# A change to a kernel

A Trainium2 kernel in raw Bass. Each change is traced through the code before it is run; then its result is given, and at the end why.

## The inputs

From the reference program:

~~~python
D_MODEL = 1024
BATCH = 1
SEQ = 256
DEPTH = 2
CTX_LEN = 256
GRID_W = 64
EPS = 1e-6
A_HEADS = 4
A_QK = 128
A_V = 256
A_WIDTH = A_HEADS * A_V
A_CHUNK = 64
F_BIAS_LO = 3.0
F_BIAS_HI = 6.0
B_HEADS = 8
B_QK = 64
B_V = 128
B_WIDTH = B_HEADS * B_V
B_QBLOCK = 128
ROPE_AXIS_DIM = B_QK // 2
ROPE_THETA = 10000.0
C_GROUPS = 4
C_GROUP_DIM = 256
C_WIDTH = C_GROUPS * C_GROUP_DIM
N_BRANCH = 3
COL_SIZES = (
    A_HEADS * A_QK, A_HEADS * A_QK, A_WIDTH, 4 * A_HEADS, A_WIDTH, A_WIDTH,
    B_HEADS * 2 * B_QK, B_HEADS * 2 * B_QK, B_WIDTH, B_WIDTH,
    C_WIDTH, C_WIDTH,
    N_BRANCH * D_MODEL,
)
D_IN = 2 * A_HEADS * A_QK + 3 * A_WIDTH + 4 * A_HEADS + 4 * B_HEADS * B_QK + 2 * B_WIDTH + 2 * C_WIDTH + N_BRANCH * D_MODEL
HEAD_DIM = 64
MEM_LEN = 256
Q_BLOCK = 128
NEG = -1e30
A_HEADS_2 = 8
A_KV_HEADS = 2
B_KV_HEADS = 2
B_WINDOW = 128
C_HEADS = 8
C_Q_RANK = 256
C_KV_RANK = 128
C_NOPE = 64
C_ROPE = 32
C_V = 64
D_HEADS = 8
D_WIN_R = 8
D_WIN_C = 16
X_HEADS = 4
def setup_inputs(seed=0):
    out = dict(first_inputs(seed))
    for name, value in second_inputs(seed + 1).items():
        if name != "x":
            out[name + "_2"] = value
    return out
def setup_inputs(seed=0):
    import zlib
    import numpy as np
    out = dict(_drawn_inputs(seed))
    spreads = {}
    factors = {'norm_w': 7.103,
     'a_norm_w': 8.0,
     'q_norm_w': 8.0,
     'k_norm_w': 8.0,
     'lambda_q1': 6.69,
     'lambda_k1': 5.162,
     'lambda_q2': 5.05,
     'lambda_k2': 6.487,
     'subln_w': 8.0,
     'g_mix_2': 3.146,
     'g_qa_2': 8.0,
     'g_ka_2': 8.0,
     'sink_b_2': 64.0,
     'g_cq_2': 8.0,
     'g_ckv_2': 8.0,
     'rpb_d_2': 4.803,
     'g_xq_2': 7.324,
     'g_mem_2': 4.435,
     'g_ffn_2': 3.16}
    for name, (base, spread) in spreads.items():
        noise = np.random.default_rng([zlib.crc32(name.encode()), seed]).standard_normal(out[name].shape)
        drawn = base * np.exp(spread * noise) if base else spread * noise
        out[name] = jnp.asarray(drawn.astype(out[name].dtype))
    for name, factor in factors.items():
        out[name] = (out[name] * factor).astype(out[name].dtype)
    return out
~~~

## The kernel

This version passes the check below. Parts that the changes do not touch are left out, as marked.

~~~python
import math
from contextlib import ExitStack
import numpy as np
import concourse.bass as bass
from concourse import mybir
F32 = mybir.dt.float32
F32R = mybir.dt.float32r
I32 = mybir.dt.int32
ALU = mybir.AluOpType
ACT = mybir.ActivationFunctionType
AX = mybir.AxisListType.X
EPS = 1e-6
# ... lines 13 to 22 left out
    def add(tag, parts, k0=0, kn=8, kind="conv"):
# ... lines 24 to 158 left out
def program(nc, wpk, xin, memt, vec, tabs, tabs2, rpb, out):
    units = plan_units()
    place, seen_tags = {}, {}
    for u, (tag, kind, *_) in enumerate(units):
# ... lines 163 to 169 left out
    words = [kn * sum(len(p[2]) for p in parts) for _, _, _, kn, parts in units]
    ctx = ExitStack()
    with ctx:
# ... lines 173 to 176 left out
        PS = ctx.enter_context(nc.psum_tensor("PS", [128, 8, 512], F32))
# ... lines 178 to 203 left out
        dve_step = signal("dve_step")
# ... lines 205 to 215 left out
        ident, o1024, o64, o128, o256, one = (tab(n) for n in (128, 1, 2, 1, 4, 4))
# ... lines 217 to 221 left out
        rope2d, rope1d, ropec, winm = (tab(512).rearrange("p (t c) -> p t c", t=2) for _ in range(4))
# ... lines 223 to 232 left out
        def bank(b):
            return PS[:, b]
# ... lines 235 to 274 left out
        Y2, _, GA, GB = (hy(2048 * i, 8, 256) for i in range(4))
# ... lines 276 to 383 left out
        csq, ksq = tm(1024, [2, 256]), tm(768, [1, 256])
        QD, KD, VD, QC, KC, VC_ = tm(7168, [4, 256]), tm(8192, [4, 256]), tm(9216, [2, 512]), tm(2560, [8, 256]), tm(5120, [8, 256]), tm(0, [2, 8, 64])
        def g_of(j):
            return tm(5120 + 512 * (j % 4), [2, 256])
        def gu_bank(j):
            return (j + 2) % 4
        def x_keys(l, h):
            return xk[:, h] if l == 0 else X[:, h, 0:256]
        def x_values(l, h, kb):
            return xv[:, kb, 128 * h:128 * h + 128] if l == 0 else X[:, 4 + 2 * kb + h // 2, 128 * (h % 2):128 * (h % 2) + 128]
        def s_bank(stage, h):
            return (2, 3, 6, 7)[h % 4]
        def y_bank(stage, h):
            if stage[0] == "x":
                return bank(h % 2)
            return bank(h // 2 % 2)
        def outputs_of(stage, p):
            return (2 * p, 2 * p + 1) if stage[0] == "x" else (p,)
        def last_head(stage, i):
            return i if stage[0] == "x" else 2 * i + 1
        y_sb, den_sb = tm(1024, [2, 256]), wtab[:].rearrange("p (a q) -> p a q", a=2)
        def head_rc(h, qt):
            return colS[:, 8 * (h % 4) + 6 + qt:8 * (h % 4) + 7 + qt]
        def stage_of(l):
            return (("ab", "cd")[l], 0)
        def tensor_program(P):
            free = {}
            def mm(o, l, r, start=True, stop=True):
                return P.x.matmul(o, l, r, start=start, stop=stop)
# ... lines 413 to 418 stand in the diff
                return mm(o, ll, rh, False, stop)
            def weights(u):
                P.wait_ge(lo_split, u)
                return unit_view(wh[:, slot(u)], u), unit_view(wl[:, slot(u)], u)
            def proj_t(o, u, c0, m, hl, ready, k0, kn, t0, n, *events, start=True, stop=True):
                w, v = weights(u)
                for k in range(kn):
                    if ready:
                        P.wait_ge(*ready(k0 + k))
                    t = mm3(o, w[:, k, c0:c0 + m], v[:, k, c0:c0 + m], hl[0][:, k0 + k, t0:t0 + n],
                            hl[1][:, k0 + k, t0:t0 + n], start and k == 0, stop and k == kn - 1)
                t.then_inc(*projected.mark(*events))
            def proj_k(o, u, hl, ready, kn, tt0, *events):
                w, v = weights(u)
                for k in range(kn):
                    if ready:
                        P.wait_ge(*ready(k))
                    t = mm3(o, hl[0][:, k, tt0:tt0 + 128], hl[1][:, k, tt0:tt0 + 128], w[:, k, 0:256], v[:, k, 0:256],
                            k == 0, k == kn - 1)
                t.then_inc(*projected.mark(*events))
            def sums(b, sqs, n, ocol, g, at_, *events):
                for i in range(n // 128):
                    for k, sq in enumerate(sqs):
                        t = mm(bank(b)[:, at_ + g * i:at_ + g * i + g], sq[:, 128 * i:128 * i + 128], ocol,
                               k == 0, k == len(sqs) - 1)
                t.then_inc(*pe_step.mark(*events))
            def spread(b, y, n, g, at_, *events):
                m = 128 // g
                for i in range(n // 128):
                    c = y[:, at_ + g * i:at_ + g * i + g]
                    for q in range(g):
                        t = mm(bank(b)[m * q:m * q + m, 128 * i:128 * i + 128], c[:, q:q + 1].to_broadcast([128, m]), ident)
                t.then_inc(*pe_step.mark(*events))
            def ada_unit(q):
# ... lines 453 to 466 left out
                for k in range(8):
                    j = 32 * (k % 4)
                    t = mm(bank(ada_bank(q))[j:j + 32, 0:256], scv[:, k], w[:, k, 0:256], k < 4, k >= 4)
                t.then_inc(*pe_step.mark(("ada_row", q), ("unit", u)))
            def ada_turn(q):
# ... lines 472 to 478 left out
                for h in range(2):
                    t = mm(bank(3 if q < 8 else 6)[:, 2 * h:2 * h + 2], rows[:, 256 * (q % 2) + 128 * h:256 * (q % 2) + 128 * h + 128], sel)
                t.then_inc(*pe_step.mark(("ada_turned", q)))
            def lam(l):
# ... lines 483 to 485 left out
                mm(bank(6)[:, 0:2], one[0:64, 0:1].to_broadcast([64, 128]), small[0:64, 0:2]).then_inc(*pe_step.mark(("lam", l)))
            def rstd_sums(l):
# ... lines 488 to 491 left out
                else:
                    for k in (0, 7):
                        if k:
                            P.wait_ge(act_step, ("square", 1, 7))
                        for i in range(4):
                            t = mm(bank(2 + i)[:, 0:1], squares[1][k][:, 128 * i:128 * i + 128], o1024[:, 0:1], k == 0, k == 7)
# ... lines 498 to 502 left out
                u = place["mem_k", j]
                w, v = unit_view(wh[:, slot(u)], u), unit_view(wl[:, slot(u)], u)
                for c in range(2):
                    for k in range(8):
                        P.wait_ge(dve_step, ("head_low", k))
                        P.wait_ge(lo_split, (u, 0) if k < cut_of(u) // 256 else u)
                        t = mm3(bank(j)[:, 256 * c:256 * c + 256], w[:, k, 128 * c:128 * c + 128], v[:, k, 128 * c:128 * c + 128],
                                MEM_HL[0][:, k], MEM_HL[1][:, k], k == 0, k == 7)
                    t.then_inc(*projected.mark(("mem_k", j), *([("unit", u)] if c else [])))
            def head_sums():
                P.wait_ge(act_step, ("mem_square", 7))
                P.wait_ge(dve_step, ("mem_squared", 6))
                sums(4, [mem_sqs[0], mem_sqs[7]], 256, o1024[:, 0:1], 1, 0, "mem_sums")
            def head_spread():
                P.wait_ge(dve_step, "mem_root")
                spread(4, colS[:, 60:62], 256, 1, 0, "mem_spread")
            def head_values(j):
                u = place["mem_v", j]
                P.wait_ge(dve_step, ("mem_k", j))
                for i in range(2):
                    proj_k(bank(j)[:, 256 * i:256 * i + 256], u, MEM_HL, None, 8, 128 * i, ("mem_v", j), *([("unit", u)] if i else []))
            def branch_a(l):
                t0, N = lay(l)
                i0 = t0 // 128
                ready = h_ready(l)
                def chunk(o, u, c0, k, a, n, *events):
                    w, v = weights(u)
                    P.wait_ge(*ready(k))
                    t = mm3(o, w[:, k, c0:c0 + 128], v[:, k, c0:c0 + 128], H[0][:, k, a:a + n], H[1][:, k, a:a + n], k == 0, k == 7)
                    if k == 7:
# ... lines 533 to 538 stand in the diff
                        if k == lag and l == 0:
                            P.wait_ge(act_step, ("mem_v", 1))
                        if k >= lag:
                            chunk(bank(0)[:, 0:N], uq, 0, k - lag, t0, N, ("a_q", l, 0))
                            chunk(bank(1), uq, 128, k - lag, 0, 512, ("a_k", l, 0), ("unit", uq))
                def qk_unit(h):
                    u = place["a_qk", 4 * l + h]
                    P.wait_ge(dve_step, ("a_z", l, h - 1, 0))
                    proj_t(bank(0)[:, 0:N], u, 0, 128, H, ready, 0, 8, t0, N, ("a_q", l, h))
                    P.wait_ge(dve_step, ("a_z", l, h - 1, 1))
                    proj_t(bank(1), u, 128, 128, H, ready, 0, 8, 0, 512, ("a_k", l, h), ("unit", u))
                def v_half(h, b):
                    u = place["a_v", 4 * l + h]
                    P.wait_ge(act_step, (("a_q", "a_k")[b], l, h))
                    for i in range(2):
                        proj_k(bank(b)[:, 256 * i:256 * i + 256], u, H, ready, 8, 128 * (2 * b + i), ("a_v", l, h, b),
                               *([("unit", u)] if b else []))
# ... lines 556 to 561 stand in the diff
                for d in range(2):
                    for j in range(4):
                        for q, src in enumerate((a_c[d], a_m[d])):
                            t = P.x.transpose(bank(7 - d)[:, 16 * q + 4 * j:16 * q + 4 * j + 4], src[:, 128 * j:128 * j + 128],
                                              ident[dirs[d], dirs[d]])
                t.then_inc(*pe_step.mark(("a_cols", l)))
                def o_gate(h):
                    u = place["a_o", 4 * l + h]
                    for c in range(2):
                        P.wait_ge(act_step, ("a_v", l, h, c))
                        proj_t(bank(c)[:, 0:N], u, 128 * c, 128, H, ready, 0, 8, t0, N, ("a_o", l, h, c), *([("unit", u)] if c else []))
                o_gate(0)
                for h in range(4):
                    if h:
                        P.wait_ge(dve_step, ("a_h", l, h - 1, 3))
                    for d in range(2):
                        t = mm(bank(2 + d)[:, t0:512], ident[dirs[d], 32 * d + h:32 * d + h + 1].to_broadcast([4, 128]), a_r[d][:, t0:512])
                    t.then_inc(*pe_step.mark(("a_pick", l, h)))
                    P.wait_ge(act_step, ("a_k", l, h))
                    if h:
                        P.wait_ge(dve_step, ("a_y", l, h - 1, 1))
                    else:
                        P.wait_ge(act_step, ("a_cm", l))
                    for j in range(4):
                        lo = a_lo(j, t0)
                        mm(bank(4 + j)[:, lo:512], a_qk[:, 1, 128 * j:128 * j + 128], a_qk[:, 0, lo:512]).then_inc(
                            *pe_step.mark(("a_s", l, h, j)))
                    if h:
                        o_gate(h)
                    u = place["a_z", 4 * l + h]
# ... lines 592 to 597 left out
                    for i in range(i0, 4):
                        if i - i0 == 3:
                            P.wait_ge(dve_step, ("a_h", l, h, i0))
                        for d in range(2):
                            js = a_keys[d][i]
                            for j in js:
                                t = mm(a_banks(l, i)[:, d, 0:257], a_dirs[d][:, j, 128 * i:128 * i + 128], a_v[:, j], j == js[0], j == js[-1])
# ... lines 605 to 664 left out
            def merge_b(l):
                t0, N = lay(l)
                base = B_BASE[l]
                def modulation(j):
                    if (q := ada_at(l, "b", j)) is not None:
                        ada_unit(q)
                        ada_turn(q - 1)
                def value(u, j, ks):
                    w, v = weights(u)
                    c = 128 * (j % 2)
                    if ks[0] == 0:
                        P.wait_ge(dve_step, ("m_value", l, "b", j - 2)) if j >= 2 else P.wait_ge(act_step, ("b_exp", l, *B_ALL[l][-1]))
                    for k in ks:
                        P.wait_ge(dve_step, ("YB", l, "b", k))
                        t = mm3(bank(2 + j % 2)[:, 0:N], w[:, k, c:c + 128], v[:, k, c:c + 128], YB[0][:, k, t0:512], YB[1][:, k, t0:512],
                                k == 0, k == 7)
                    if ks[-1] == 7:
                        t.then_inc(*projected.mark(("m_value", l, "b", j), *([("unit", u)] if c else [])))
                for j in range(8):
                    u = place["m_b", 8 * l + j // 2]
                    slot_b(l, base + j)
                    if j >= 2:
                        P.wait_ge(act_step, ("m_gate", l, "b", j - 2))
                    elif l == 0:
                        P.wait_ge(dve_step, ("b_z", l, 3, j))
                    else:
                        P.wait_ge(*((dve_step, ("b_z", l, 3, 1)) if j == 0 else (act_step, ("b_v", l, 3, 1))))
                    proj_t(bank(j % 2)[:, 0:N], u, 128 * (j % 2), 128, H, h_ready(l), 0, 8, t0, N, ("m_gate", l, "b", j),
                           *([("unit", u)] if j % 2 else []))
                    if j % 2:
                        modulation(j // 2)
                u = place["m_b", 8 * l + 4]
# ... lines 697 to 703 stand in the diff
                for j in range(2, 8):
                    u = place["m_b", 8 * l + 4 + j // 2]
                    value(u, j, range(8))
                    if j % 2:
                        modulation(4 + j // 2)
            def slot_b(l, n):
                t0, N = lay(l)
                if pg := B_OUT[l].get(n):
                    P.wait_ge(dve_step, ("b_yo", l, *pg))
                    P.wait_ge(*free[6])
                    for i in range(4):
                        t = turned(bank(6)[:, 128 * i:128 * i + 128], b_yt[b_group(l, *pg) % 2][:, i])
                    t.then_inc(*pe_step.mark(("b_yt", l, *pg)))
                    free[6] = dve_step, b_out(l, *pg)[1][0]
                if pj := B_SCORES[l].get(n):
                    a, t_, nk = b_tile(l, pj[1])
                    P.wait_ge(act_step, ("b_qk", l, pj[0], a))
                    if before := b_prev(l, *pj):
                        P.wait_ge(act_step, ("b_exp", l, *before))
                    else:
                        P.wait_ge(dve_step, ("m_value", l, "a", 7))
                    for m in range(2):
                        t = mm(bank(2 + m)[:, 0:nk], b_qt[a][64 * m:64 * m + 64, 0, 128 * t_:128 * t_ + 128],
                               b_qt[a][64 * m:64 * m + 64, 1, 0:nk])
                    t.then_inc(*pe_step.mark(("b_s", l, *pj)))
                if pj := B_TURNS[l].get(n):
                    a, t_, nk = b_tile(l, pj[1])
                    P.wait_ge(dve_step, ("b_w", l, *pj))
                    if before := b_prev(l, *pj):
# ... lines 733 to 736 left out
                if pj := B_VALUES[l].get(n):
# ... lines 738 to 743 left out
                    for kb in range(nk // 128):
                        t = mm(bank(5)[:, 128 * i:128 * i + 128], b_wt[pj[1] % 2][:, 128 * kb:128 * kb + 128], b_v[pj[0] % 2][:, kb, a],
                               kb == 0, kb == nk // 128 - 1)
                    t.then_inc(*pe_step.mark(("b_pv", l, *pj)))
            def branch_b(l):
# ... lines 749 to 754 left out
                if l == 0:
                    for t_ in range(2):
                        for c, cols in enumerate((ident, perm1)):
                            mm(bank(6)[:, 128 * c + 64 * t_:128 * c + 64 * t_ + 64], rope1[0:64, c, 128 * t_:128 * t_ + 128],
                               by_half(cols[0:64, 0:64]))
                for c in range(2):
                    t = mm(bank(6)[:, 256 + 64 * c:320 + 64 * c], vcol(("qnw", "knw")[c] + str(l))[0:64].to_broadcast([64, 128]),
                           by_half(ident[0:64, 0:64]))
# ... lines 763 to 798 left out
            def branch_c(l):
# ... lines 800 to 803 left out
                def output(g):
                    P.wait_ge(act_step, ("c_uc", l, g, 0))
                    P.wait_ge(dve_step, ("c_uc", l, g, 1))
                    for kc in range(2):
# ... lines 808 to 810 left out
                        for s in seqs:
                            for a, z, col in ((0, 129, 0), (129, 256, 256)):
                                for c in range(2):
                                    t = mm(bank(6 + kc)[:, 256 * s + a:256 * s + z], CS[:, c, col + 128 * kc:col + 128 * kc + 128],
                                           c_uc[:, c, s, a:z], c == 0, c == 1)
                        t.then_inc(*pe_step.mark(("c_f2", l, g, kc)))
                for g in range(4):
# ... lines 818 to 825 left out
                        if c in seqs:
                            P.wait_ge(act_step, ("c_u", l, g, c))
                        elif g == 0:
                            P.wait_ge(act_step, ("m_gate", l, "b", 6))
                        else:
                            P.wait_ge(act_step, ("c_z", l, g - 1, 0))
                        proj_t(bank(c)[:, 0:N], u, 128 * c, 128, H, ready, 0, 8, t0, N, ("c_z", l, g, c), *([("unit", u)] if c else []))
                    if g:
                        output(g - 1)
                    P.wait_ge(act_step, ("c_u", l, g, 1))
                    for c in range(2):
                        if g:
                            P.wait_ge(dve_step if c else act_step, ("c_uc", l, g - 1, c))
                        else:
                            P.wait_ge(dve_step, ("m_value", l, "b", 6 + c))
                        for s in seqs:
                            for t_ in range(2):
                                t = mm(bank(2 + c)[:, 256 * s:256 * s + 256], c_u[:, 2 * s + t_, 128 * c:128 * c + 128], CS[:, t_, 512:768],
                                       t_ == 0, t_ == 1)
                        t.then_inc(*pe_step.mark(("c_f1", l, g, c)))
                return output
            def project_out(l):
                t0, N = lay(l)
                for j in range(4):
                    u = place["w_out", 4 * l + j]
                    for h in range(2):
                        P.wait_ge(dve_step, ("X", l, 2 * j + h - 2)) if j else P.wait_ge(act_step, ("m_gate", l, "c", 6 + h))
                        proj_t(bank(h)[:, 0:N], u, 128 * h, 128, H, lambda k: (dve_step, ("merged", l, k)), 0, 8, t0, N,
                               ("w_out", l, 2 * j + h), *([("unit", u)] if h else []))
# ... lines 855 to 861 stand in the diff
                P.wait_ge(dve_step, ("squared", name, 6))
                if name == "gmix0":
                    P.wait_ge(dve_step, ("mem", 7))
                sums(6, [sqs[0], sqs[7]], 256, o1024[:, 0:1], 1, 0, (name, "sums"))
            def norm_spread(name):
                P.wait_ge(dve_step, (name, "root"))
                spread(6, inv, 256, 1, 0, (name, "spread"))
            def normed(name):
                return lambda k: (dve_step, (name, k))
            def mem(k):
                return dve_step, ("mem_low", k)
            def two(u, b, hl, ready, event):
                for c in range(2):
                    proj_t(bank(b)[:, 256 * c:256 * c + 256], u, 128 * c, 128, hl, ready, 0, 8, 0, 256, event, *([("unit", u)] if c else []))
            def twok(u, b, hl, ready, event):
                for i in range(2):
                    proj_k(bank(b)[:, 256 * i:256 * i + 256], u, hl, ready, 8, 128 * i, event, *([("unit", u)] if i else []))
            def resid(stage, tag, n_units, kn, cols, first_free):
                l = stage[1]
                for j in range(n_units):
                    u = place[tag, j + (n_units * l if tag == "x_o" else 0)]
                    for i in range(cols // 256):
                        b = i % 2 if cols > 256 else j % 2
                        x = (cols // 256) * j + i
                        P.wait_ge(*first_free(b)) if x < 2 else P.wait_ge(dve_step, (stage, "x", x - 2))
                        for c in range(2):
                            proj_t(bank(b)[:, 256 * c:256 * c + 256], u, 256 * i + 128 * c, 128, Y2, lambda k: (dve_step, (stage, "y", k)),
                                   0, kn, 0, 256, (stage, "x", x), *([("unit", u)] if c and i == cols // 256 - 1 else []))
            def heads(stage, n_heads, qf, kf, vf, ofun, first_s, first_t, ofree, need, between=None):
                def scores(s):
                    for h in (2 * s, 2 * s + 1):
                        need(h)
                        P.wait_ge(*freed(stage, h - 4)) if s >= 2 else first_s(h)
                    for qt in range(2):
                        for h in (2 * s, 2 * s + 1):
                            t = mm(v2(s_bank(stage, h))[:, qt], qf(h, qt), kf(h))
                            if qt:
                                t.then_inc(*pe_step.mark((stage, "s", h)))
                def denominators(p):
                    for h in (2 * p, 2 * p + 1):
                        P.wait_ge(dve_step, (stage, "rc", h))
                        ofree(h)
                    for qt in range(2):
                        for h in (2 * p, 2 * p + 1):
                            m = ofun(h).shape[0]
                            o = 0 if m == 128 else 64 * (h % 2)
                            t = mm(y_bank(stage, h)[o:o + m, 256 + 128 * qt:384 + 128 * qt], head_rc(h, qt).to_broadcast([128, m]), ident)
                            if qt:
                                t.then_inc(*pe_step.mark((stage, "den", h)))
                scores(0)
# ... lines 912 to 917 stand in the diff
                        denominators(s - 2)
                        for h in (2 * s - 4, 2 * s - 3):
                            P.wait_ge(act_step, (stage, "wt", h))
                        for kb in range(2):
                            for h in (2 * s - 4, 2 * s - 3):
                                t = mm(ofun(h), vf(h, kb), SMT[:, h % 2, kb], kb == 0, kb == 1)
                                if kb:
                                    t.then_inc(*pe_step.mark((stage, "pv", h)))
                    if 1 <= s <= n_heads // 2:
                        for h in (2 * s - 2, 2 * s - 1):
                            P.wait_ge(act_step, (stage, "exp", h))
                            P.wait_ge(act_step, (stage, "wt", h - 2)) if s >= 2 else first_t(h)
                            for kb in range(2):
                                for qt in range(2):
                                    t = turned(bank(4 + h % 2)[:, 256 * kb + 128 * qt:256 * kb + 128 * qt + 128],
                                               SM[h % 4][:, qt, 128 * kb:128 * kb + 128])
                            t.then_inc(*pe_step.mark((stage, "wt", h)))
            def memory(i, half, b):
                tag, j = ("x_k", "x_v")[i // 2], i % 2
                u = place[tag, j]
                if tag == "x_k":
                    proj_t(bank(b)[:, 256 * half:256 * half + 256], u, 128 * half, 128, M2, mem, 0, 8, 0, 256, (tag, 0, j),
                           *([("unit", u)] if half else []))
                else:
                    proj_k(bank(b)[:, 256 * half:256 * half + 256], u, M2, mem, 8, 128 * half, (tag, 0, j),
                           *([("unit", u)] if half else []))
            def rope(key, src, n, perm, m, b, after):
                P.wait_ge(*after)
                for i in range(n):
                    t = mm(bank(b)[0:m, 256 * i:256 * i + 256], perm[0:m, 0:m], src[0:m, i])
                t.then_inc(*pe_step.mark((key, "rot")))
            def self_attention():
                hm = normed("gmix0")
                P.wait_ge(consts_in, "second")
                u = place["ab_k", 0]
                P.wait_ge(act_step, ("x_k", 0, 0))
                two(u, 0, GA, hm, "ab_k")
                u = place["ab_v", 0]
                P.wait_ge(act_step, ("x_k", 0, 1))
                twok(u, 1, GA, hm, "ab_v")
                P.wait_ge(act_step, "ab_ksq")
                P.wait_ge(act_step, ("rs", "gmix0"))
                sums(6, [sqk], 256, b_ocol, 2, 0, "ab_k0_sums")
                for i in range(4):
                    kind, j = divmod(i, 2)
                    u = place["ab_q", i]
                    if i >= 2:
                        P.wait_ge(dve_step, ("ab_q", i - 2))
                    elif i == 0:
                        P.wait_ge(dve_step, "ab_k")
                    else:
                        P.wait_ge(act_step, "ab_v")
                    for c in range(2):
# ... lines 971 to 982 stand in the diff
                            P.wait_ge(act_step, ("ab_qsq", 1))
                            P.wait_ge(dve_step, ("ab_q_norm", 0))
                            sums(6, [tm(512, [512])], 512, b_ocol, 2, 0, ("ab_q_sums", 1))
                    if i == 1:
                        P.wait_ge(act_step, ("ab_qsq", 0))
                        sums(6, [tm(0, [512])], 512, b_ocol, 2, 0, ("ab_q_sums", 0))
                    if i == 2:
                        rope("ab_q0", tm(2560, [2, 256]), 2, perm2, 128, 4, (dve_step, ("ab_q_norm", 0)))
                P.wait_ge(dve_step, ("ab_q_root", 1))
                spread(6, colS[:, 40:48], 512, 2, 0, ("ab_q_spread", 1))
                for half in range(2):
                    memory(2, half, 2)
                P.wait_ge(dve_step, "ab_k0_rope")
                rope("ab_q1", tm(3072, [2, 256]), 2, perm2, 128, 7, (dve_step, ("ab_q_norm", 1)))
                P.wait_ge(dve_step, "ab_k1_rope")
                rope("ab_q2", tm(3584, [2, 256]), 2, perm2, 128, 5, (dve_step, ("ab_q", 2)))
                P.wait_ge(dve_step, "ab_q0_rope")
                rope("ab_q3", tm(4096, [2, 256]), 2, perm2, 128, 4, (dve_step, ("ab_q", 3)))
                for half in range(2):
                    memory(3, half, 3)
                def qf(h, qt):
                    p, o = h % 8, 64 * (h % 2)
                    return (Q, QB)[h // 8][o:o + 64, p // 2, 128 * qt:128 * qt + 128]
                def kf(h):
                    return K[64 * (h % 2):64 * (h % 2) + 64, h // 8]
                def vf(h, kb):
                    o = 128 * (h // 8) + 64 * (h % 2)
                    return VV[:, kb, o:o + 64]
                def ofun(h):
                    return y_bank(("ab", 0), h)[64 * (h % 2):64 * (h % 2) + 64, 0:256]
                def ofree(h):
                    P.wait_ge(dve_step, (("ab", 0), "o", h // 2 - 2) if h >= 4 else ("ab_q", 3))
                def need(h):
                    P.wait_ge(dve_step, "ab_q1_rope" if h < 8 else "ab_q3_rope")
                    P.wait_ge(act_step, "ab_v")
                heads(("ab", 0), 16, qf, kf, vf, ofun,
                      lambda h: P.wait_ge(*((act_step, ("x_v", 0, h)) if h < 2 else (dve_step, ("ab_q", 3)))),
                      lambda h: P.wait_ge(dve_step, ("ab_q3_rope", "ab_q2_rope")[h]), ofree, need)
                resid(("ab", 0), "ab_out", 4, 8, 256, lambda b: (dve_step, (("ab", 0), "o", 6 + b)))
            def latent_attention():
# ... lines 1023 to 1033 stand in the diff
                for k in range(8):
                    for n_, (a_, b_) in enumerate(((w, GB[0]), (w, GB[1]), (v, GB[0]))):
                        t = mm(bank(0)[0:32, 0:256], a_[:, k, 128:160], b_[:, k, 0:256], k == 0 and n_ == 0, k == 7 and n_ == 2)
                t.then_inc(*projected.mark("kr", ("unit", u)))
                P.wait_ge(act_step, "cq_sq")
                P.wait_ge(act_step, ("rs", "gmix1"))
                sums(6, [csq[:, 0], csq[:, 1]], 256, o256[:, 0:1], 1, 0, "cq_sums")
                for i in range(4):
                    kind, j = divmod(i, 2)
                    u = place[("d_q", "d_k")[kind], j]
                    if i >= 2:
                        P.wait_ge(dve_step, ("d_qk", i - 2))
                    else:
                        P.wait_ge(dve_step, ("kr", "ckv_raw")[j])
                    two(u, j, GB, hm, ("d_qk", i))
                    if i == 0:
                        P.wait_ge(dve_step, "cq_root")
                        spread(6, colS[:, 40:42], 256, 1, 0, "cq_spread")
                    if i == 1:
                        P.wait_ge(dve_step, "kr")
                        mm(bank(7)[64:96, 0:256], permc[64:96, 64:96], kr[64:96, 0]).then_inc(*pe_step.mark("kr_rot"))
                        P.wait_ge(dve_step, "cq_norm")
                        P.wait_ge(act_step, "ckv_sq")
                        sums(6, [ksq[:, 0]], 256, o128[:, 0:1], 1, 0, "ckv_sums")
                    if i == 2:
                        P.wait_ge(dve_step, "ckv_root")
                        spread(6, colS[:, 40:42], 256, 1, 0, "ckv_spread")
                for j in range(2):
                    u = place["d_v", j]
                    P.wait_ge(dve_step, ("d_qk", 2 + j))
                    twok(u, j, GB, hm, ("d_v", j))
                u = place["uq", 0]
                P.wait_ge(dve_step, "cq")
                for h in range(8):
                    b = h // 2 % 2
                    P.wait_ge(act_step, ("qc", h // 2 - 2) if h >= 4 else ("d_v", b))
                    proj_t(bank(b)[0:96, 256 * (h % 2):256 * (h % 2) + 256], u, 96 * h, 96, CQ, None, 0, 2, 0, 256, ("qc", h // 2),
                           *([("unit", u)] if h == 7 else []))
                    if h in (3, 5, 7):
                        i = h // 2 - 1
                        if i == 2:
                            P.wait_ge(dve_step, "qc0_rope")
                        rope(f"qc{i}", QC[:, 2 * i:2 * i + 2], 2, permc, 96, 6 + (i + 0) % 2, (act_step, ("qc", i)))
                u = place["ukv", 0]
                P.wait_ge(dve_step, "ckv")
# ... lines 1079 to 1084 stand in the diff
                    proj_t(bank(b)[0:64, 256 * (h % 2):256 * (h % 2) + 256], u, 128 * h, 64, CKV, None, 0, 1, 0, 256, ("kc", h // 2))
                w, v = weights(u)
                for i in range(2):
                    wv = lambda z: z[:, 0].rearrange("p (h c) -> p h c", c=128)[:, :, 64:128]
                    P.wait_ge(act_step, ("kc", 2 + i))
                    for n_, (a_, b_) in enumerate(((CKV[0], w), (CKV[0], v), (CKV[1], w))):
                        t = mm(bank(i), a_[:, 0, 128 * i:128 * i + 128], wv(b_), n_ == 0, n_ == 2)
                    t.then_inc(*projected.mark(("vc", i), *([("unit", u)] if i else [])))
                def qf(h, qt):
                    o = 64 * (h % 2)
                    return QC[0:96, h, 128 * qt:128 * qt + 128] if h < 8 else QD[o:o + 64, h % 8 // 2, 128 * qt:128 * qt + 128]
                def kf(h):
                    o = 64 * (h % 2)
                    return KC[0:96, h] if h < 8 else KD[o:o + 64, h % 8 // 2]
                def vf(h, kb):
                    return VC_[:, kb, h] if h < 8 else VD[:, kb, 64 * (h % 8):64 * (h % 8) + 64]
                def ofun(h):
                    return y_bank(("cd", 0), h)[64 * (h % 2):64 * (h % 2) + 64, 0:256]
                def ofree(h):
                    P.wait_ge(dve_step, (("cd", 0), "o", h // 2 - 2)) if h >= 4 else P.wait_ge(act_step, ("vc", h // 2))
                def need(h):
                    if h < 8:
                        P.wait_ge(act_step, "kc")
                        P.wait_ge(act_step, ("vc", 1))
                        P.wait_ge(dve_step, "qc3_rope")
                heads(("cd", 0), 16, qf, kf, vf, ofun, lambda h: None, lambda h: None, ofree, need)
                resid(("cd", 0), "cd_out", 4, 8, 256, lambda b: (dve_step, (("cd", 0), "o", 6 + b)))
            def freed(stage, h):
                masked = stage[0] in ("ab", "cd") and h >= 8
                return (dve_step, (stage, "masked", h)) if masked else (act_step, (stage, "exp", h))
            def second_block(l):
# ... lines 1116 to 1122 left out
                        else:
                            norm_spread("gmix0")
                    self_attention()
                else:
                    latent_attention()
                for j in range(2):
                    u = place["x_q", 2 * l + j]
                    P.wait_ge(dve_step, (stage_of(l), "x", 2 + j))
                    two(u, j, GA, normed(f"gxq{l}"), ("xq", l, j))
                    if j == 0:
                        norm_sums(f"gxq{l}")
                def need(h):
                    P.wait_ge(act_step, ("xq", l, 1))
                    if l:
                        P.wait_ge(mem_in, "projected")
                    if h >= 2:
                        P.wait_ge(dve_step, (f"gxq{l}", "root"))
                def ofree(h):
                    if h >= 2:
                        P.wait_ge(dve_step, (("x", l), "o", h - 2))
                heads(("x", l), 4, lambda h, qt: Q[:, h, 128 * qt:128 * qt + 128], lambda h: x_keys(l, h),
                      lambda h, kb: x_values(l, h, kb), lambda h: bank(h % 2)[:, 0:256],
                      lambda h: None, lambda h: None, ofree, need)
                resid(("x", l), "x_o", 2, 4, 512, lambda b: (dve_step, (("x", l), "o", 2 + b)))
                for j in range(22):
                    u = place["gu", 22 * l + j]
                    if j >= 4:
                        P.wait_ge(dve_step, ("gu_in", l, j - 4))
                    elif j < 2:
# ... lines 1152 to 1157 stand in the diff
                    if j == 1:
                        norm_spread(f"gffn{l}")
                for j in range(8):
                    for i in range(2):
                        u = place["dn", 16 * l + 2 * j + i]
                        if i == 0:
                            P.wait_ge(dve_step, ("dn", l, j - 2) if j >= 2 else ("gu_in", l, 18 + j))
                        proj_t(bank(j % 2)[:, 0:256], u, 0, 128, MID, lambda k: (pool_step, ("mid", l, k)), 11 * i, 11, 0, 256,
                               ("dn", l, j, i), ("unit", u), start=i == 0, stop=i == 1)
            P.wait_ge(consts_in, "first")
            P.wait_ge(pool_step, "constants")
# ... lines 1169 to 1174 stand in the diff
            rstd_sums(0)
            head_spread()
# ... lines 1177 to 1183 stand in the diff
                    ada_turn(q - 1)
                if q == 1:
                    rstd_spread(0)
            ada_turn(NADA - 1)
            head_values(1)
            for l in range(2):
                branch_a(l)
                merge(l, "a", lambda h: outputs_turned(l, h))
                branch_b(l)
                merge_b(l)
                merge(l, "c", branch_c(l))
                project_out(l)
            for l in range(2):
                second_block(l)
            norm_sums("gfin")
            norm_spread("gfin")
        def scalar_program(A):
            def act(o, i, f, *events, **kw):
                return A.x.activation(o, i, f, **kw).then_inc(*act_step.mark(*events))
            def convert(u):
                if u is None:
                    return
                n, c, s, r = words[u], cut_of(u), slot(u), ring_slot(u)
                A.wait_ge(raw_in[r], u)
                if (before := unit_before(u)) is not None:
                    A.wait_ge(projected, ("unit", before))
                A.x.activation(wh[:, s, 0:c], raw[:, r, 0:c], ACT.Copy).then_inc(*hi_split.mark((u, 0)))
                A.x.activation(wh[:, s, c:n], raw[:, r, c:n], ACT.Copy).then_inc(*hi_split.mark((u, 1)))
            def high(u, part):
# ... lines 1213 to 1597 left out
            def self_attention():
# ... lines 1599 to 1615 left out
                heads(("ab", 0), 16, lambda h: h >= 8, lambda h, qt: 0.125,
                      lambda h: (h % 8) // 2 + 4 * (h % 2) if h >= 8 else None, lambda h: None)
                resid_units("ab_out", 0, 4, ("ab", 0), "gxq0")
# ... lines 1619 to 1627 left out
            def latent_attention():
# ... lines 1629 to 1663 left out
                heads(("cd", 0), 16, lambda h: h >= 8, lambda h, qt: 96.0 ** -0.5 if h < 8 else 0.125, lambda h: None, None)
                resid_units("cd_out", 0, 4, ("cd", 0), "gxq1")
# ... lines 1666 to 1745 left out
        def vector_program(D):
# ... lines 1747 to 2296 left out
            def self_attention():
# ... lines 2298 to 2340 left out
                heads(("ab", 0), 16, lambda h: 0.125, lambda h: winm if h >= 8 else None,
                      lambda h: (h % 8) // 2 + 4 * (h % 2) if h >= 8 else None)
                resid(("ab", 0), "ab_out", 0, 4, 256, "gxq0")
            def latent_attention():
# ... lines 2345 to 2398 left out
                heads(("cd", 0), 16, lambda h: 96.0 ** -0.5 if h < 8 else 0.125,
                      lambda h: BB[:, :, h % 8].rearrange("p q r k -> p q (r k)") if h >= 8 else None, lambda h: None)
                resid(("cd", 0), "cd_out", 0, 4, 256, "gxq1")
            def second_block(l):
# ... lines 2403 to 2428 left out
                def scaled(j):
# ... lines 2430 to 2433 left out
                    tt(g_of(j), v2(gu_bank(j)), rs2x2, ALU.mult, ("gu_in", l, j))
# ... lines 2435 to 2464 left out
            D.x.reduce_sum(sel, ident.rearrange("p (j c) -> p c j", j=4)[:, 0:2], AX).then_inc(*dve_step.mark("sel"))
# ... lines 2466 to 2621 left out
        def sync_program(S):
# ... lines 2623 to 2651 left out
            S.x.dma_start(ident, tabs[:, 0:128]).then_inc(*consts_in.mark("first", by=16))
# ... lines 2653 to 2695 left out
        for _ in range(2):
# ... lines 2697 to 2704 left out
        def _(e):
            sync_program(Lane(e, True))
        @block.tensor
        def _(e):
            tensor_program(Lane(e, True))
        @block.scalar
        def _(e):
            scalar_program(Lane(e, True))
        @block.vector
        def _(e):
            vector_program(Lane(e, True))
        @block.gpsimd
        def _(e):
# ... lines 2718 to 2839 left out
~~~

## The check

Each version is built for the chip and then run in the instruction-level simulator with its race detector on. The run must end, and the outputs must be finite and agree with the reference within bounds. A version can fail by a data race, a semaphore race, a deadlock, NaN or inf, wrong values, a read of memory that it has not written, or a refusal by the build. The simulator fills memory that was never written with NaN and refuses most reads of bytes that still belong to an earlier tile.

## Change 1, to the kernel above

~~~diff
--- before.py
+++ after.py
@@ -413,6 +413,9 @@
             def turned(o, i):
                 p = i.shape[0]
                 return P.x.transpose(o, i, ident[0:p, 0:p])
+            def keep(n, o):
+                for _ in range(n):
+                    mm(o, ident, ident)
             def mm3(o, lh, ll, rh, rl, start, stop):
                 mm(o, lh, rh, start, False)
                 mm(o, lh, rl, False, False)
@@ -533,6 +536,8 @@
                         t.then_inc(*projected.mark(*events))
                 def first_units(lag):
                     ug, uq = place["gate", l], place["a_qk", 4 * l]
+                    if l:
+                        keep(10, bank(7)[:, 0:128])
                     for k in range(8 + lag):
                         if k < 8:
                             chunk(bank(2), ug, 0, k, 0, 512, ("gate", l), ("unit", ug))
@@ -556,6 +561,8 @@
                 if l:
                     P.wait_ge(dve_step, ("X", 0, 7))
                 first_units(2 if l else 8)
+                if l:
+                    keep(14, bank(7)[:, 0:128])
                 for b in range(2):
                     v_half(0, b)
                 P.wait_ge(dve_step, ("a_rc", l))
@@ -697,7 +704,11 @@
                 for j in range(2):
                     slot_b(l, base + 8 + j)
                     value(u, j, range(7 - l))
+                if l:
+                    keep(10, bank(7)[:, 0:128])
                 slot_b(l, base + 10)
+                if l:
+                    keep(5, bank(7)[:, 0:128])
                 for j in range(2):
                     value(u, j, range(7 - l, 8))
                 modulation(4)
@@ -855,7 +866,9 @@
                     if l == 0 and j == 0:
                         ada_turn(23)
                 if l == 0:
+                    keep(6, bank(7)[:, 0:128])
                     rstd_sums(1)
+                    keep(6, bank(7)[:, 0:128])
                     rstd_spread(1)
             def norm_sums(name):
                 P.wait_ge(act_step, ("square", name, 7))
@@ -912,6 +925,8 @@
                 for s in range(n_heads // 2 + 2):
                     if between:
                         between(s)
+                    if s == 1:
+                        keep({"ab": 17, "cd": 7, "x": 6}[stage[0]], bank(4 if stage[0] == "x" else 0)[:, 0:128])
                     if s + 1 < n_heads // 2:
                         scores(s + 1)
                     if s >= 2:
@@ -971,12 +986,14 @@
                         proj_t(bank(j)[:, 256 * c:256 * c + 256], u, 128 * c, 128, GA, hm, 0, 8, 0, 256, ("ab_q", i),
                                *([("unit", u)] if c else []))
                         if c == 0 and i == 0:
+                            keep(10, bank(4)[:, 0:128])
                             P.wait_ge(dve_step, "ab_k0_root")
                             spread(6, colS[:, 40:44], 256, 2, 0, "ab_k0_spread")
                         if c == 0 and i == 1:
                             rope("ab_k0", kraw[:, 0:1], 1, perm2, 128, 7, (dve_step, "ab_k0_norm"))
                             rope("ab_k1", kraw[:, 1:2], 1, perm2, 128, 5, (dve_step, "ab_k"))
                         if c == 0 and i == 2:
+                            keep(7, bank(4)[:, 0:128])
                             P.wait_ge(dve_step, ("ab_q_root", 0))
                             spread(6, colS[:, 40:48], 512, 2, 0, ("ab_q_spread", 0))
                         if c == 0 and i == 3:
@@ -1023,11 +1040,13 @@
                 hm = normed("gmix1")
                 u = place["cq", 0]
                 P.wait_ge(dve_step, ("dn", 0, 6))
+                keep(3, bank(0)[:, 0:128])
                 two(u, 0, GB, hm, "cq")
                 norm_sums("gmix1")
                 u = place["ckv", 0]
                 P.wait_ge(dve_step, ("dn", 0, 7))
                 proj_t(bank(1)[:, 0:256], u, 0, 128, GB, hm, 0, 8, 0, 256, "ckv")
+                keep(7, bank(4)[:, 0:128])
                 norm_spread("gmix1")
                 P.wait_ge(dve_step, "cq_raw")
                 w, v = weights(u)
@@ -1079,6 +1098,7 @@
                 for h in range(8):
                     if h == 2:
                         P.wait_ge(dve_step, "qc1_rope")
+                        keep(5, bank(4)[:, 0:128])
                         rope("qc3", QC[:, 6:8], 2, permc, 96, 7, (act_step, ("qc", 3)))
                     b = h // 2 % 2
                     P.wait_ge(act_step, ("kc", h // 2 - 2) if h >= 4 else ("qc", 2 + b))
@@ -1152,6 +1172,8 @@
                         P.wait_ge(act_step, (("x", l), "exp", j))
                     else:
                         P.wait_ge(dve_step, (("x", l), "x", j))
+                    if j == 0:
+                        keep(4, bank(gu_bank(0))[:, 0:128])
                     two(u, gu_bank(j), GB, normed(f"gffn{l}"), ("gu", l, j))
                     if j == 0:
                         norm_sums(f"gffn{l}")
@@ -1169,6 +1191,7 @@
             P.wait_ge(dve_step, "halves")
             lam(0)
             lam(1)
+            keep(18, bank(7)[:, 0:128])
             head_keys(0)
             head_sums()
             head_keys(1)
@@ -1177,7 +1200,9 @@
             ada_unit(0)
             for q in range(1, NADA):
                 if q == 6:
+                    keep(6, bank(2)[:, 0:128])
                     ada_turn(5)
+                    keep(9, bank(2)[:, 0:128])
                     head_values(0)
                 ada_unit(q)
                 if q != 6:
~~~

### Trace

1. Hunks in order.
 - `keep(n, o)`: n matmuls of `ident` by `ident` into `o`, with start and stop both true, no semaphore.
 - `first_units`, l=1: 10 into bank 7.
 - After `first_units`, l=1: 14 into bank 7.
 - `merge_b`, l=1: 10 and 5 into bank 7, around `slot_b(l, base + 10)`.
 - `project_out`, l=0: 6 and 6 into bank 7, around `rstd_sums(1)`.
 - `heads`, s=1: 17 or 7 into bank 0 (ab, cd), 6 into bank 4 (x).
 - `self_attention`: 10 (i=0) and 7 (i=2) into bank 4.
 - `latent_attention`: 3 into bank 0, 7 and later 5 into bank 4.
 - `gu`, j=0: 4 into bank `gu_bank(0)`.
 - Start: 18 into bank 7. Modulation loop, q=6: 6 and 9 into bank 2.

2. Operand legality. `mm(o, ident, ident)` has stationary [128,128], moving [128,128] and output [128,128], 512 bytes of one bank. `ident` is filled by `S.x.dma_start(ident, tabs[:, 0:128])`, marked "first", and the tensor program starts with `P.wait_ge(consts_in, "first")`. The earliest `keep` stands after it. `spread` already streams `ident` through `mm`. No count moves, since `keep` marks no event, and a matmul without an increment cannot leave a wait short.

3. Two dangers remain for each site. The Trainium skill's PSUM page says that a first matmul clears the written bits of the whole 2 KiB bank on the quadrants written, so an open group anywhere in the bank would be spoilt. It also says that any other engine's access to that bank and quadrant at the same time is a collision. So each bank needs no open group, no live data in columns 0 to 127, and every earlier reader ordered before.

4. Start, bank 7. Before it stand `lam(0)` and `lam(1)`, both in bank 6. No printed instruction has used bank 7 yet, and `head_keys` uses banks 0 and 1. Later writers of bank 7 are on the same queue, whose matmuls complete in program order.

5. q=6, bank 2. The printed neighbours: `ada_turn(5)` writes `bank(3 if q < 8 else 6)`, so 3; `head_values(0)` writes bank 0. Could `ada_row` 5 or a spread of rstd sit in bank 2? `ada_bank` and the body of `rstd_spread` are left out. The first `keep(6, ...)` precedes the waits of `ada_turn(5)`, so `ada_bank(5)` equal to 2 would be a collision with its reader. The spread came at q=1, and the loop has since run `ada_turn(1)` to `ada_turn(4)`, whose waits are left out. No printed line shows a conflict; the place stays open as a risk.

6. `project_out(0)`, bank 7. The last printed user is branch C's `bank(6 + kc)` with kc=1. The projection waits `("merged", l, k)` for every k through 7, which depends on those outputs being consumed. `ada_turn(23)` stands at j=0, before the first `keep`, so a modulation row in bank 7 would be copied out by then. `rstd_sums(1)` writes banks 2 to 5 one column each and is closed between the two keeps. `rstd_spread(1)` follows the second one on the queue.

7. `first_units(2)` at l=1. `P.wait_ge(dve_step, ("X", 0, 7))` comes first. Between the project_out keeps and here only `rstd_spread(1)` is issued. If it wrote bank 7, its reader would matter, but its bank is not printed. The chunk groups opened in `first_units` are in banks 2, 0 and 1; the 10 matmuls stand before k=0 and the 14 after the last k. `a_cols` writes `bank(7 - d)` only after both and after `v_half`.

8. `merge_b(1)`. Value groups for j=0,1 are left open after `range(6)`, in banks 2 and 3, while the keeps run. Bank 7 is a different bank, so those bits stay. `slot_b` prints banks 2 and 3 for scores, 5 for values and 6 for output. The turns' bank (lines 733 to 736) is left out. Were it 7, the final turns would have to be evacuated before the value matmul that reads `b_wt`, and the final output at about slot base+10 follows that value matmul. Modulation might use bank 7, but `ada_turn(23)` ended in layer 0, and the keeps are for l=1 only. No conflict is visible.

9. `heads`, ab, bank 0. Trips: `scores(0)`; s=0 `scores(1)`; s=1 keep, `scores(2)`, transposes to banks 4 and 5; s=2 `denominators(0)` writes bank 0. Thus keep comes before `ofree`. Its previous content is `ab_q` i=2, read under `("ab_q", 2)`. `rope("ab_q2", ...)` waits for that event, and ab_q3's for the next, both before `heads`. The `ab_v`/`ab_q` reads of bank 0 by ScalarE precede: `ab_qsq` 0 is waited at i=1. Closed. Scores are in 2, 3, 6, 7. At middle s=5 nothing is added, nor at s=9.

10. `heads`, cd. Bank 0 last held `("vc", 0)`, read by ScalarE. The keep is ahead of `ofree`'s wait, yet `need(0)` in `scores(0)` waits `act_step, ("vc", 1)`, a later value of the same ordered engine. That covers vc 0.

11. `heads`, x. Bank 4 was last turned into by the preceding 16-head stage, at h=14; s=9 waits `(stage, "wt", 14)` on ScalarE before its value matmuls. `resid` and `x_q` use banks 0 and 1, `norm_sums` bank 6. At s=1 the keep precedes the first transpose into bank 4.

12. `self_attention`, bank 4. Printed writes at i=0 to 2: sums and spreads in bank 6, ropes of ab_k in 7 and 5. `rope("ab_q0", ..., 4, ...)` stands after the c loop of i=2, whereas keep(7) is inside c=0 of i=2, so it is earlier. The proj group of c=0 is stopped by then and lies in bank 0.

13. `latent_attention`. keep(3) into bank 0 follows `("dn", 0, 6)`, the reader of bank 6%2=0. keep(7) into bank 4: the x stage's s=3 waited wt for h=2,3, and s=2 for h=0,1; `gu_bank` gives 2,3,0,1 only. keep(5) at h=2: ropes there use 6 and 7, projections 0 and 1, and bank 4 is not reused until the heads transposes.

14. `gu` j=0: `gu_bank(0)` = 2. The wait `(("x", l), "exp", 0)` stands just before, and `s_bank` of head 0 is 2. The keep follows the wait and precedes `two`, which restarts the bank.

15. Weighing: every printed site has its bank free and no group open. The riskiest access on printed lines is the cd keep into bank 0 ahead of `ofree`, closed by `P.wait_ge(act_step, ("vc", 1))` in `need`. The residual risk is a bank collision at q=6 in bank 2 or in `merge_b(1)`, where the banks are left out. The forecast is that this version will pass.

Verdict before the run: it passes the check (chance of passing: 77 in 100).

### Result

The version passed the check. It also gave the right result on a Trainium2 chip.

## Why change 1 passed

A near version failed with a data race:

~~~text
PsumBankConflict: PSUM bank conflict (core 0): DVE READ(PS) and the earlier PE WRITE(PS) both use PSUM bank 6, partitions 0-31, and nothing orders them: the earlier instruction is PE instruction #10083 and engine DVE is only synchronized with PE instructions through #10050.
Prior Instruction I-11434 :  PE Matmult out=[dt.float32@PS_set+3328:[[4096, 128], [1, 128]]] in=[dt.float32@T_set:[[2572, 128], [1, 128]], dt.float32@T_set:[[2572, 128], [1, 128]]] start_tensor_calc=True stop_tensor_calc=True tile_size=(128, 128) tile_position=(0, 0) 
[cut]
~~~

From that version to this one:

~~~diff
--- before.py
+++ after.py
@@ -987,5 +987,5 @@
                                *([("unit", u)] if c else []))
                         if c == 0 and i == 0:
-                            keep(10, bank(6)[:, 256:384])
+                            keep(10, bank(4)[:, 0:128])
                             P.wait_ge(dve_step, "ab_k0_root")
                             spread(6, colS[:, 40:44], 256, 2, 0, "ab_k0_spread")
@@ -994,5 +994,5 @@
                             rope("ab_k1", kraw[:, 1:2], 1, perm2, 128, 5, (dve_step, "ab_k"))
                         if c == 0 and i == 2:
-                            keep(7, bank(6)[:, 256:384])
+                            keep(7, bank(4)[:, 0:128])
                             P.wait_ge(dve_step, ("ab_q_root", 0))
                             spread(6, colS[:, 40:48], 512, 2, 0, ("ab_q_spread", 0))
@@ -1047,5 +1047,5 @@
                 P.wait_ge(dve_step, ("dn", 0, 7))
                 proj_t(bank(1)[:, 0:256], u, 0, 128, GB, hm, 0, 8, 0, 256, "ckv")
-                keep(7, bank(6)[:, 256:384])
+                keep(7, bank(4)[:, 0:128])
                 norm_spread("gmix1")
                 P.wait_ge(dve_step, "cq_raw")
@@ -1099,5 +1099,5 @@
                     if h == 2:
                         P.wait_ge(dve_step, "qc1_rope")
-                        keep(5, bank(7)[:, 0:128])
+                        keep(5, bank(4)[:, 0:128])
                         rope("qc3", QC[:, 6:8], 2, permc, 96, 7, (act_step, ("qc", 3)))
                     b = h // 2 % 2
~~~

The four keeps that the repair moved to bank 4 sit where the tensor queue is about to wait for another engine's result. At `keep(10, bank(4)[:, 0:128])` the next line is `P.wait_ge(dve_step, "ab_k0_root")`, so DVE may still be working on `ab_k0_sums`, which `sums(6, [sqk], ...)` left in bank 6.

The near version wrote `bank(6)[:, 256:384]` there. The message's offset 3328 is 6 × 512 + 256, exactly that slice, with a DVE read that nothing orders. Disjoint columns do not help. The rule is in the message (same bank, partitions 0-31) and in the Trainium skill's PSUM page, which guards by bank × quadrant.

The keep before `("ab_q_root", 0)` and the one before `norm_spread("gmix1")` have the same shape, but with 7 matmuls each; the message's #10083 is 33 after #10050, and after the 24 matmuls of `proj_t` only the keep of 10 reaches that far, so the pair is the one at `"ab_k0_root"`.

Bank 4 holds here. In self attention the printed writes before both keeps go to banks 0, 1, 5, 6 and 7, and `rope("ab_q0", ..., 4, ...)` comes later. In latent attention the cross-attention's `P.wait_ge(act_step, (stage, "wt", h))` has covered the last readers. Bank 4's readers before `self_attention` lie in left-out lines.

The trace in hindsight. The forecast was right. Steps 12 and 13 decided it for the moved keeps, by showing bank 4 idle at those places; they did not ask why a bank awaiting a root would be unsafe. Step 12 also leaves out bank 4's readers from before self attention.

Step 9 is false in "The `ab_v`/`ab_q` reads of bank 0": `twok(u, 1, GA, hm, "ab_v")` puts ab_v in bank 1, and bank 0 held `ab_k`.

Steps 5, 7 and 8 rested on left-out banks (`ada_bank`, `rstd_spread`, the turns). Step 6 assumed that `("merged", l, k)` implies bank 7's outputs were consumed, and that a modulation row was copied out. Step 8's "about slot base+10" is a guess. The pass settles these doubts for the simulator; the chip run gave the right result.

To carry over. When filler matmuls are put just before a wait for another engine's result, check that this engine's source is not in the filler's PSUM bank and quadrant; other columns of the bank are no protection.
